# A change to a kernel

A Trainium2 kernel in raw Bass. Each change is traced through the code before it is run; then its result is given, and at the end why.

## The inputs

From the reference program:

~~~python
D_MODEL = 1024
BATCH = 1
SEQ = 1024
DEPTH = 1
PLE_DIM = 256
GDN_HEADS = 4
GDN_HEAD_DIM = 128
GDN_WIDTH = GDN_HEADS * GDN_HEAD_DIM
GDN_CONV = 4
GDN_CHUNK = 64
SB_HEADS = 8
SB_HEAD_DIM = 64
SB_WIDTH = SB_HEADS * SB_HEAD_DIM
SB_BLOCK = 128
D_MIX = GDN_WIDTH + SB_WIDTH
IN_COLS = 4 * GDN_WIDTH + 2 * GDN_HEADS + 3 * SB_WIDTH
N_GROUPS = 8
EXPERTS_PER_GROUP = 8
N_EXPERTS = N_GROUPS * EXPERTS_PER_GROUP
TOP_K = 2
D_EXPERT = D_MODEL // 4
MOE_BLOCK = 128
EPS = 1e-6
kernel_name = 'hybrid_gdn_stickbreak_hmoe_block'
_drawn_inputs = setup_inputs
def setup_inputs(seed: int = 0) -> dict:
    key = jax.random.key(seed)
    ks = jax.random.split(key, 22)
    f32 = jnp.float32
    def normal(k, shape, scale):
        return jax.random.normal(k, shape, f32) * scale
    def gain(k, shape):
        return 1.0 + 0.02 * jax.random.normal(k, shape, f32)
    return {
        'x': normal(ks[0], (BATCH, SEQ, D_MODEL), 1.0),
        'p': normal(ks[1], (DEPTH, BATCH, SEQ, PLE_DIM), 1.0),
        'ln_mix': gain(ks[2], (DEPTH, D_MODEL)),
        'w_in': normal(ks[3], (DEPTH, D_MODEL, IN_COLS), D_MODEL ** -0.5),
        'conv_w': normal(ks[4], (DEPTH, GDN_CONV, 3 * GDN_WIDTH), GDN_CONV ** -0.5),
        'a_log': jnp.log(jax.random.uniform(ks[5], (DEPTH, GDN_HEADS), f32, 1.0, 16.0)),
        'dt_bias': normal(ks[6], (DEPTH, GDN_HEADS), 0.1),
        'gdn_norm_w': gain(ks[7], (DEPTH, GDN_HEAD_DIM)),
        'sb_norm_w': gain(ks[8], (DEPTH, SB_HEAD_DIM)),
        'w_out': normal(ks[9], (DEPTH, D_MIX, D_MODEL), D_MIX ** -0.5),
        'ln_moe': gain(ks[10], (DEPTH, D_MODEL)),
        'w_router_group': normal(ks[11], (DEPTH, D_MODEL, N_GROUPS), D_MODEL ** -0.5),
        'b_router_group': normal(ks[12], (DEPTH, N_GROUPS), 0.01),
        'w_router_expert': normal(ks[13], (DEPTH, D_MODEL, N_EXPERTS), D_MODEL ** -0.5),
        'b_router_expert': normal(ks[14], (DEPTH, N_EXPERTS), 0.01),
        'w_expert_gate': normal(ks[15], (DEPTH, N_EXPERTS, D_MODEL, D_EXPERT), D_MODEL ** -0.5),
        'w_expert_up': normal(ks[16], (DEPTH, N_EXPERTS, D_MODEL, D_EXPERT), D_MODEL ** -0.5),
        'w_expert_down': normal(ks[17], (DEPTH, N_EXPERTS, D_EXPERT, D_MODEL), D_EXPERT ** -0.5),
        'ln_ple': gain(ks[18], (DEPTH, D_MODEL)),
        'w_ple_gate': normal(ks[19], (DEPTH, D_MODEL, D_MODEL), D_MODEL ** -0.5),
        'w_ple_proj': normal(ks[20], (DEPTH, PLE_DIM, D_MODEL), PLE_DIM ** -0.5),
        'ln_final': gain(ks[21], (D_MODEL,)),
    }
def setup_inputs(seed=0):
    import zlib
    import numpy as np
    out = dict(_drawn_inputs(seed))
    spreads = {}
    factors = {'a_log': 5.089,
     'dt_bias': 8.0,
     'gdn_norm_w': 5.471,
     'sb_norm_w': 3.176,
     'ln_moe': 3.077,
     'b_router_group': 6.598,
     'b_router_expert': 6.183,
     'ln_ple': 8.0,
     'ln_final': 2.748}
    for name, (base, spread) in spreads.items():
        noise = np.random.default_rng([zlib.crc32(name.encode()), seed]).standard_normal(out[name].shape)
        drawn = base * np.exp(spread * noise) if base else spread * noise
        out[name] = jnp.asarray(drawn.astype(out[name].dtype))
    for name, factor in factors.items():
        out[name] = (out[name] * factor).astype(out[name].dtype)
    return out
~~~

## The kernel

This version passes the check below. Parts that the changes do not touch are left out, as marked.

~~~python
import numpy as np
import concourse.bass as bass
from concourse import mybir
from contextlib import ExitStack
F32 = mybir.dt.float32
BF16 = mybir.dt.bfloat16
I32 = mybir.dt.int32
U32 = mybir.dt.uint32
ALU = mybir.AluOpType
ACT = mybir.ActivationFunctionType
AX = mybir.AxisListType
ds = bass.ds
P = 128
SEQ, D = 1024, 1024
NT = SEQ // P
KT = D // P
GH, GD, CONV = 4, 128, 4
GW = GH * GD
SH, SD = 8, 64
# ... lines 20 to 29 left out
NG, EPG, NE, DE, PLE = 8, 8, 64, 256, 256
EPS = 1e-6
# ... lines 32 to 44 left out
def stage_front(nc, A, S):
    x, w_in = A["x"], A["w_in"][0]
# ... lines 47 to 52 left out
    ident, v_sb, mx = S["ident"], S["v_sb"], S["mx"]
# ... lines 54 to 59 left out
    with ExitStack() as ctx:
        sb = lambda n, s, d=F32: ctx.enter_context(nc.sbuf_tensor(n, s, d))
        pb = lambda n, s, d=F32: ctx.enter_context(nc.psum_tensor(n, s, d))
        sems = []
        def sem(n):
            sems.append(nc.alloc_semaphore(n))
            return sems[-1]
# ... lines 67 to 71 left out
        y_sb = sb("y_sb", [P, 2, SEQ])
# ... lines 73 to 94 left out
        x_sb = mx
        z_sb = mx[:, 0:NT // 2, :].rearrange("p a (b n) -> p (a b) n", b=2)
        xn = [row_b[:, s].rearrange("p n m -> p (n m)")[:, 0:D] for s in range(2)]
# ... lines 98 to 129 left out
        with nc.Block() as block:
            @block.sync
            def _(sp):
# ... lines 133 to 212 left out
            def _(pe):
                def transposes(t):
                    pe.wait_ge(xn_done, t + 1)
                    if t >= 2:
                        pe.wait_ge(hT_done, t - 1)
                    for k in range(KT):
                        last = pe.transpose(pst[t % 2][:, k, :], xn[t % 2][:, k::KT], ident[:])
                    last.then_inc(tr_done, 1)
                def project(ct, half):
                    s = ct % 2
                    if half == 0:
                        pe.wait_ge(w_in_sem[s], 16 * (ct // 2 + 1))
                        if ct >= 2:
                            pe.wait_ge(ch_copied, ct - 1)
                    pe.wait_ge(hT_done, NT // 2 if ct == 0 and half == 0 else NT)
                    c = slice(half * 512, half * 512 + 512)
                    for k in range(KT):
                        last = pe.matmul(ps[s][:, c], w_ct[:, s, k, :], hT[:, k, c], start=k == 0, stop=k == KT - 1)
                    if half:
                        last.then_inc(ch_done, 1)
# ... lines 233 to 292 left out
            def _(act):
# ... lines 294 to 357 left out
            def _(dve):
# ... lines 359 to 384 left out
                step = [0]
# ... lines 386 to 469 left out
            def _(pool):
                pool.memset(neghalf[:], -0.5).then_inc(nh_done, 1)
                pool.wait_ge(nh_done, 1)
                for t in range(NT):
                    pool.wait_ge(ss_done, t + 1)
                    pool.tensor_scalar(rsx[:, t:t + 1], ssx[:, t:t + 1], 1.0 / D, EPS, ALU.mult, ALU.add).then_inc(ms_done, 1)
                    pool.wait_ge(ms_done, t + 1)
                    pool.tensor_tensor(rsx[:, t:t + 1], rsx[:, t:t + 1], neghalf[:], ALU.pow).then_inc(rs_done, 1)
                for c in range(NT):
                    hs = slice(c * GH, (c + 1) * GH)
                    pool.wait_ge(mat_done, c + 1)
                    pool.affine_select(out=decay_qk[:, hs], in_=decay_qk[:, hs], compare_op=ALU.is_ge, fill=0.0, base=0,
                                       pattern=[[0, GH], [1, P]], channel_multiplier=-1)
                    pool.affine_select(out=decay_kk[:, hs], in_=decay_kk[:, hs], compare_op=ALU.is_gt, fill=0.0, base=0,
                                       pattern=[[0, GH], [1, P]], channel_multiplier=-1).then_inc(sel_done, 1)
# ... lines 485 to 488 left out
def stage_mixers(nc, A, S):
    ident, masks, dmask = S["ident"], S["masks"], S["dmask"]
# ... lines 491 to 495 left out
    v_sb, mx, x_diag = S["v_sb"], S["mx"], S["x_diag"]
# ... lines 497 to 499 left out
    with ExitStack() as ctx:
        sb = lambda n, s, d=F32: ctx.enter_context(nc.sbuf_tensor(n, s, d))
        pb = lambda n, s, d=F32: ctx.enter_context(nc.psum_tensor(n, s, d))
        sem = lambda n: ctx.enter_context(nc.semaphore(n))
# ... lines 504 to 524 left out
        passed = sem("passed")
        pool_step = sem("pool_step")
        qk_done, vt_done, kt_done, xt_done, XT_ok = (sem(n) for n in ("qk_done", "vt_done", "kt_done", "xt_done", "XT_ok"))
# ... lines 528 to 544 left out
        with nc.Block() as block:
            @block.sync
            def _(sp):
# ... lines 548 to 573 left out
            def _(pe):
# ... lines 575 to 586 left out
                def transposes(i, k):
                    t, c0, c1 = STRIPS[k]
                    pe.wait_ge(w_done, i * NS + (k + 3))
                    pe.wait_ge(ev_done, i * NS + (k + 1))
                    for b in range((c1 - c0) // P):
                        last = pe.transpose(TB[k % 2][:, b * P:(b + 1) * P], wt[:, k % 3, b * P:(b + 1) * P], ident[:])
                    last.then_inc(tr_done, 1)
# ... lines 594 to 690 left out
            def _(act):
                flat = lambda x: x[:].rearrange("p h n -> p (h n)")
# ... lines 693 to 741 left out
            def _(dve):
# ... lines 743 to 831 left out
            def _(pool):
# ... lines 833 to 878 left out
def tiles_skewed(e, step):
    step(0, 0, 0, True, False)
    with e.Fori(0, NT // 2 - 1) as j:
        step(2 * j + 1, 1, j, False, False)
        step(2 * j + 2, 0, j + 1, False, False)
    step(NT - 1, 1, NT // 2 - 1, False, True)
def stage_output_projection(nc, A, S):
    ident, mx, lg_sb = (S[n] for n in ("ident", "mx", "lg_sb"))
# ... lines 887 to 892 left out
    with ExitStack() as ctx:
        sb = lambda n, s, d=F32: ctx.enter_context(nc.sbuf_tensor(n, s, d))
        pb = lambda n, s, d=F32: ctx.enter_context(nc.psum_tensor(n, s, d))
        sem = lambda n: ctx.enter_context(nc.semaphore(n))
        x_sb = sb("o_x", [P, 2, D])
        nh = sb("o_nh", [P, SH])
# ... lines 899 to 907 left out
        p_h = pb("p_h", [P, KT, P])
        p_x = pb("p_x", [P, 2, 512])
# ... lines 910 to 917 left out
        passed = sem("o_passed")
# ... lines 919 to 921 left out
        with nc.Block() as block:
            @block.sync
            def _(sp):
# ... lines 925 to 945 left out
            def _(pool):
# ... lines 947 to 960 left out
                def step(t, s, half_t, first, last):
                    if not last:
                        heads_rms(t + 1, 1 - s)
                    if first:
                        pool.wait_ge(gs_sum, 1)
                        pool.tensor_scalar(gss[:], gss[:], 1.0 / GD, EPS, ALU.mult, ALU.add).then_inc(gs_step, 1)
                        pool.wait_ge(gs_step, 1)
                        pool.tensor_tensor(gss[:], gss[:], nh[:, 0:GH], ALU.pow).then_inc(gs_ok, 1)
                    row_rms(t, s)
# ... lines 970 to 972 left out
            def _(act):
# ... lines 974 to 992 left out
                def step(t, s, half_t, first, last):
                    if not first:
                        if not last:
                            head_squares(t + 1, 1 - s, t)
                        h_copy(t - 1)
                    if not last:
                        copy_g(t + 1, 1 - s)
                        copy_s(t + 1, 1 - s)
                    h_squares(t, s)
# ... lines 1002 to 1010 left out
            def _(dve):
# ... lines 1012 to 1027 left out
                def biases(t):
                    dve.wait_ge(r_done, t + 1)
                    dve.tensor_tensor(lg_sb[:, ds(t, 1), :].rearrange("p a n -> p (a n)"), p_r[:], b_r[:], ALU.add).then_inc(lg_ok, 1)
                def gated_last():
                    g = row(NT - 1, slice(0, GW))
                    dve.wait_ge(gsq_ok, 1)
                    dve.tensor_reduce(gss[:], hsq[:, 0:GW].rearrange("p (h n) -> p h n", h=GH), AX.X, ALU.add).then_inc(gs_sum, 1)
                    dve.wait_ge(gs_ok, 1)
                    dve.tensor_tensor(g.rearrange("p (h n) -> p h n", h=GH), g.rearrange("p (h n) -> p h n", h=GH),
                                      gss[:].unsqueeze(2).to_broadcast([P, GH, GD]), ALU.mult).then_inc(gz_step, 1)
# ... lines 1038 to 1064 left out
            def _(pe):
# ... lines 1066 to 1078 left out
                def project(s, k0):
                    for half in range(2):
                        for k in range(k0, k0 + HK):
                            last = pe.matmul(p_x[:, half, :], mT[:, s, k, :], w_o[:, k, half * 512:half * 512 + 512],
                                             start=k == 0, stop=k == KT - 1)
                    if k0:
                        last.then_inc(mm_done, 1)
# ... lines 1086 to 1097 left out
                def step(t, s, half_t, first, last):
                    pe.wait_ge(gT_ok, t + 1)
                    if not first:
                        pe.wait_ge(x_ok, t)
                    project(s, 0)
                    if first:
                        turn_s(0, True)
                    else:
                        h_transposes(t - 1, 1 - s)
                    if not last:
                        if t == NT - 2:
                            pe.wait_ge(g_ok, 1)
                        turn_g(t + 1, False)
                        turn_s(t + 1, False)
                    pe.wait_ge(sT_ok, t + 1)
                    project(s, HK)
                    if not first:
                        route(t - 1)
# ... lines 1116 to 1122 left out
def stage_route(nc, A, S):
    lg, gates, onehot, rank, npass = (S[n] for n in ("lg_sb", "gates", "onehot", "rank", "npass"))
    with ExitStack() as ctx:
        sb = lambda n, s, d=F32: ctx.enter_context(nc.sbuf_tensor(n, s, d))
        pb = lambda n, s, d=F32: ctx.enter_context(nc.psum_tensor(n, s, d))
        sem = lambda n: ctx.enter_context(nc.semaphore(n))
# ... lines 1129 to 1137 left out
        before = sb("before", [P, P], BF16)
# ... lines 1139 to 1143 left out
        with nc.Block() as block:
            @block.gpsimd
            def _(pool):
                pool.iota(i8[:], pattern=[[1, NG]], base=-NG, channel_multiplier=0, allow_small_or_imprecise_dtypes=True).then_inc(g_ok, 1)
                pool.iota(i64[:], pattern=[[1, NE]], base=0, channel_multiplier=0, allow_small_or_imprecise_dtypes=True).then_inc(g_ok, 1)
                pool.memset(ones[:], 1.0).then_inc(g_ok, 1)
                pool.memset(before[:], 1.0).then_inc(g_ok, 1)
                pool.wait_ge(g_ok, 4)
                pool.affine_select(out=before[:], in_=before[:], compare_op=ALU.is_gt, fill=0.0, base=0,
                                   pattern=[[1, P]], channel_multiplier=-1).then_inc(g_ok, 1)
            @block.scalar
            def _(act):
                act.wait_ge(v, 2)
                act.activation(ge[:], gd[:], ACT.Exp).then_inc(a, 1)
                act.wait_ge(v, E2)
                act.activation(e2[:], m2[:], ACT.Exp).then_inc(a, 1)
            @block.vector
            def _(dve):
# ... lines 1162 to 1211 left out
            def _(pe):
                pe.wait_ge(v, HOT)
                pe.wait_ge(g_ok, 5)
                for t in range(NT):
                    pe.matmul(ps_rank[:, t, :], before[:], hot[:, t, :], start=True, stop=t == 0)
                    for u in range(t):
                        pe.matmul(ps_rank[:, t, :], ones[:], hot[:, u, :], start=False, stop=u == t - 1)
                for t in range(NT):
                    last = pe.matmul(ps_cnt[:], ones[:], hot[:, t, :], start=t == 0, stop=t == NT - 1)
                last.then_inc(pe_ok, 1)
E2, HOT = 14, 25
NPAIR = NE // 2
def load_gate_up(sp, A, S, x, s):
    dst = S["w_gu"][:, s].rearrange("p (e a n) -> p e a n", e=2, a=2)
    for e in range(2):
# ... lines 1227 to 1233 stand in the diff
    wdn = A["w_expert_down"][0].rearrange("e (p c) d -> e p (c d)", c=2)
    NP, NPS, NL = NPAIR, NPAIR // 2, NPAIR // 2 - 1
    with ExitStack() as ctx:
        sb = lambda n, s, d=F32: ctx.enter_context(nc.sbuf_tensor(n, s, d))
        pb = lambda n, s, d=F32: ctx.enter_context(nc.psum_tensor(n, s, d))
        sem = lambda n: ctx.enter_context(nc.semaphore(n))
# ... lines 1240 to 1247 stand in the diff
        token_at = sb("token_at", [P, 2], I32)
        row_at = sb("row_at", [P, 2], I32)
        xg = sb("xg", [P, 2, D])
        xT = sb("xT", [P, 2, KT, P])
        sg = sb("sg", [P, DE])
        hs = sb("hs", [P, DE])
        hT = sb("hTe", [P, 2, P])
        ys = sb("ys", [P, 2, D])
        p_x = pb("pe_x", [P, KT, P])
        p_y = pb("pe_y", [P, D])
# ... lines 1258 to 1264 stand in the diff
        pset, vset, token_ok, row_ok, ple_in = sem("e_pset"), sem("e_vset"), sem("token_ok"), sem("row_ok"), sem("ple_in")
        passed = sem("e_passed")
        hot_ok, tab_pe, tab_step, tab_ok = sem("hot_ok"), sem("tab_pe"), sem("tab_step"), sem("tab_ok")
        xt_done, xT_ok, gu_done, sg_ok, hs_ok, ht_done, hT_ok, y_done, ys_ok = (sem(n) for n in (
            "xt_done", "xT_ok", "gu_done", "sg_ok", "ehs_ok", "ht_done", "hTe_ok", "y_done", "ys_ok"))
        def pairs(e, first, body, last):
            first()
            with e.Fori(0, NL) as j:
# ... lines 1273 to 1275 left out
        def passes(e, one_pass):
            n = e.value_load(npass[0:1, 0:1], min_val=1, max_val=SEQ // CAP)
            with e.Fori(0, n) as b:
                one_pass(b)
            return n
        with nc.Block() as block:
            @block.sync
            def _(sp):
                def load_down(x, s):
                    for e in range(2):
                        sp.dma_start(w_d[:, s, e].rearrange("p c d -> p (c d)"),
                                     wdn[ds(x * 2 + e, 1)].rearrange("a p n -> p (a n)")).then_inc(dn_in[s], 16)
                load_down(0, 0)
                load_down(1, 1)
                def one_pass(b):
                    with sp.Fori(0, NL) as j:
                        for s in range(2):
                            x = (b * (NP - 2) + j * 2 + (2 + s)) % NP
                            sp.wait_ge(gu_done, b * NP + j * 2 + (s + 2))
                            load_gate_up(sp, A, S, x, s)
                            sp.wait_ge(y_done, b * NP + j * 2 + (s + 2))
# ... lines 1297 to 1304 stand in the diff
                          allow_small_or_imprecise_dtypes=True).then_inc(pset, 1)
                for k in range(2):
                    pool.iota(choice[:, 0, :, k], pattern=[[2 * P, NT]], base=k + 1, channel_multiplier=2,
                              allow_small_or_imprecise_dtypes=True).then_inc(pset, 1)
                    pool.iota(choice[:, 1, :, k], pattern=[[P, NT]], base=1, channel_multiplier=1,
                              allow_small_or_imprecise_dtypes=True).then_inc(pset, 1)
                pool.memset(xg[:], 0.0).then_inc(pset, 1)
                pool.memset(row_at[:], int(FAR)).then_inc(pset, 1)
                pool.memset(ys[:], 0.0).then_inc(pset, 1)
                pool.wait_ge(pset, 8)
                for s in range(2):
                    pool.indirect_dma_start(out=y_d, out_offset=bass.IndirectOffsetOnAxis(ap=row_at[:, s:s + 1].bitcast(U32), axis=0),
                                            in_=ys[:, s, :], in_offset=None,
                                            bounds_check=2 * SEQ - 1, oob_is_err=False).then_inc(y_out[s], 16)
                def gather(col, s, n):
                    pool.sem_inc(passed, 1)
                    pool.tensor_copy(token_at[:, s:s + 1], tab[:, 1, ds(col, 1)]).then_inc(token_ok, 1)
                    pool.wait_ge(token_ok, n + 1)
                    pool.sem_inc(passed, 1)
# ... lines 1324 to 1326 left out
                def scatter(col, s, n, nth):
                    pool.wait_ge(y_out[s], nth * 16 + 16)
                    pool.sem_inc(passed, 1)
                    pool.tensor_copy(row_at[:, s:s + 1], tab[:, 0, ds(col, 1)]).then_inc(row_ok, 1)
                    pool.wait_ge(row_ok, n + 1)
                    pool.wait_ge(ys_ok, n + 2)
                    pool.sem_inc(passed, 1)
                    pool.indirect_dma_start(out=y_d, out_offset=bass.IndirectOffsetOnAxis(ap=row_at[:, s:s + 1].bitcast(U32), axis=0),
                                            in_=ys[:, s, :], in_offset=None,
                                            bounds_check=2 * SEQ - 1, oob_is_err=False).then_inc(y_out[s], 16)
                def one_pass(b):
# ... lines 1338 to 1340 left out
                    pool.wait_ge(xt_done, b * NP + 1)
                    gather(column(0), 0, b * NP)
                    gather(column(1), 1, b * NP + 1)
                    def body(q, s, j, r):
                        pool.wait_ge(xt_done, b * NP + q + 1)
                        gather(column(q + 1), r, b * NP + q + 1)
                        scatter(column(q - 1), r, b * NP + q - 1, b * NPS + j)
                    def last():
# ... lines 1349 to 1357 stand in the diff
                    pe.wait_ge(xg_in[s], nth * 16 + 16)
                    pe.wait_ge(xT_ok, n + 1)
                    pe.sem_inc(passed, 1)
                    for k in range(KT):
                        last = pe.transpose(p_x[:, k, :], xg[:, s, k::KT], ident[:])
                    last.then_inc(xt_done, 1)
                def gate_up(s, n, loads):
                    wv = w_gu[:, s].rearrange("p (e a k f) -> p e a k f", e=2, a=2, k=KT)
                    pe.wait_ge(gu_in[s], loads * 64)
                    pe.wait_ge(xT_ok, n + 2)
# ... lines 1368 to 1372 left out
                    last.then_inc(gu_done, 1)
# ... lines 1374 to 1389 left out
                def one_pass(b):
# ... lines 1391 to 1407 left out
                    def last():
                        gate_up(1, n0 + (NP - 1), b * NL + NPS)
                        down(0, n0 + (NP - 2), b * NL + NPS)
                        hidden(n0 + (NP - 1))
                        down(1, n0 + (NP - 1), b * NL + NPS)
                    pairs(pe, first, body, last)
                pe.sem_inc(xt_done, 1)
                pe.sem_inc(gu_done, 1)
                pe.sem_inc(ht_done, 1)
# ... lines 1417 to 1422 stand in the diff
                    with act.Fori(0, NPS) as j:
                        for r in range(2):
                            n = b * NP + j * 2 + r
                            act.wait_ge(gu_done, n + 2)
                            act.wait_ge(hs_ok, n + 1)
                            act.activation(sg[:], p_gu[:, 0:DE], ACT.Silu).then_inc(sg_ok, 1)
                            act.wait_ge(ht_done, n + 2)
                            act.wait_ge(y_done, n + 1)
# ... lines 1431 to 1439 stand in the diff
                dve.sem_inc(hs_ok, 1)
                dve.sem_inc(ys_ok, 1)
                dve.wait_ge(pset, 8)
                for k in range(2):
                    for a in range(2):
                        dve.tensor_tensor(val[:, k, a], onehot[:, k], choice[:, a, :, k].unsqueeze(2).to_broadcast([P, NT, NE]),
                                          ALU.mult).then_inc(vset, 1)
                dve.wait_ge(vset, 4)
                def take(s, n):
                    dve.wait_ge(xt_done, n + 2)
                    dve.tensor_copy(xT[:, s], p_x[:]).then_inc(xT_ok, 1)
                def combine(n):
                    dve.wait_ge(sg_ok, n + 1)
                    dve.wait_ge(ht_done, n + 1)
                    dve.tensor_tensor(hs[:], sg[:], p_gu[:, DE:], ALU.mult).then_inc(hs_ok, 1)
                def give(s, n, nth):
                    dve.wait_ge(y_done, n + 2)
                    dve.wait_ge(y_out[s], nth * 16 + 16)
                    dve.tensor_copy(ys[:, s], p_y[:]).then_inc(ys_ok, 1)
                def table(b):
# ... lines 1460 to 1464 left out
                    dve.tensor_scalar(rank[:], rank[:], -float(CAP), None, ALU.add).then_inc(tab_step, 1)
                    dve.wait_ge(tab_pe, b + 1)
                    dve.tensor_scalar(empty[:], p_tab[:], 0.0, FAR, ALU.is_equal, ALU.mult).then_inc(tab_step, 1)
                    dve.wait_ge(tab_step, b * 3 + 2)
                    dve.scalar_tensor_tensor(tabf[:], p_tab[:], -1.0, empty[:], ALU.add, ALU.add).then_inc(tab_step, 1)
                    dve.wait_ge(tab_step, b * 3 + 3)
                    for s in range(2):
                        dve.wait_ge(y_out[s], b * (NPS * 16) + 16)
# ... lines 1473 to 1475 left out
                def one_pass(b):
# ... lines 1477 to 1479 left out
                    def first():
                        combine(n0)
                        take(1, n0 + 1)
                    def body(q, s, j, r):
                        combine(n0 + q)
                        give(r, n0 + q - 1, b * NPS + j)
                        take(r, n0 + q + 1)
                    def last():
                        combine(n0 + (NP - 1))
                        give(0, n0 + (NP - 2), b * NPS + NL)
# ... lines 1490 to 1682 stand in the diff
         "rows_d": dram("rows_d", [3 * TH, P]),
         "lb_d": dram("lb_d", [TH, NBLK, BS, BS]), "xb_d": dram("xb_d", [TH, NBLK, BS, BS]), "h_d": dram("h_d", [SEQ, D]), "y_d": dram("y_d", [2 * SEQ, D])}
    with ExitStack() as whole:
        def keep(stack, name, shape, dtype=F32):
            S[name] = stack.enter_context(nc.sbuf_tensor(name, shape, dtype))
        keep(whole, "ident", [P, P])
        keep(whole, "mx", [P, NT, D])
        late = whole.enter_context(ExitStack())
# ... lines 1691 to 1693 left out
        S["z_in"] = [late.enter_context(nc.semaphore(f"z_in{s}")) for s in range(2)]
        for name in ("wo_in", "nw_in", "wo_ok", "small_in"):
            S[name] = late.enter_context(nc.semaphore(name))
        with ExitStack() as mixing:
# ... lines 1698 to 1708 left out
            for name in ("chunk_in", "head_in"):
                S[name] = [mixing.enter_context(nc.semaphore(f"{name}{s}")) for s in range(2)]
            for name in ("mask_in", "dmask_in"):
                S[name] = mixing.enter_context(nc.semaphore(name))
# ... lines 1713 to 1716 left out
        S["w_g"] = S["w_gu"][:, 0].rearrange("p (k n) -> p k n", k=KT)
        S["gu_in"] = [whole.enter_context(nc.semaphore(f"gu_in{s}")) for s in range(2)]
        keep(whole, "lnp", [P, KT])
        with ExitStack() as moe:
            keep(moe, "onehot", [P, 2, NT, NE])
            keep(moe, "rank", [P, 2, NT])
            keep(moe, "npass", [P, 1], I32)
            keep(moe, "lg_sb", [P, NT, NG + NE])
# ... lines 1725 to 1732 stand in the diff
    nc = bacc.Bacc("TRN2", target_bir_lowering=False, num_devices=1)
    arrays, A = {}, {}
    for name, a in {**inputs, **shape_constants()}.items():
        a = np.ascontiguousarray(a)
        arrays[f"in_{name}"] = a
        A[name] = nc.dram_tensor(f"in_{name}", a.shape, mybir.dt.from_np(a.dtype), kind="ExternalInput").ap()
    A["out"] = nc.dram_tensor("out_0", (1, SEQ, D), F32, kind="ExternalOutput").ap()
# ... lines 1740 to 1742 left out
~~~

## The check

Each version is built for the chip and then run in the instruction-level simulator with its race detector on. The run must end, and the outputs must be finite and agree with the reference within bounds. A version can fail by a data race, a semaphore race, a deadlock, NaN or inf, wrong values, a read of memory that it has not written, or a refusal by the build. The simulator fills memory that was never written with NaN and refuses most reads of bytes that still belong to an earlier tile. The race detector takes semaphore waits and drains, with what follows from them, as order. Queue order serves between TensorE's matmuls and transposes, except in the row-tile case below; on another engine it does not order a compute instruction's write after an earlier compute instruction's read, whatever the distance. It also counts as data races, when nothing orders them, two engines on one PSUM bank and 32-partition quadrant, reads included; two matmuls from different row tiles of one tiling mode into one bank and quadrant; and two Pool instructions in which different Q7 cores both read or both write the same 16 partitions, the cores being counted from each operand's start partition. A wait on an engine's compute instruction covers its earlier compute instructions. Most reads of SBUF or PSUM bytes last written under another tensor's name are refused, padding included.

## Change 1, to the kernel above

~~~diff
--- before.py
+++ after.py
@@ -1227,7 +1227,8 @@
         for a, name in enumerate(("w_expert_gate", "w_expert_up")):
             w = A[name][0].rearrange("e (p k) f -> e p (k f)", k=KT)
             sp.dma_start(dst[:, e, a], w[ds(x * 2 + e, 1)].rearrange("a p n -> p (a n)")).then_inc(S["gu_in"][s], 16)
-def stage_experts(nc, A, S):
+EARLY = 5
+def stage_experts_and_embedding(nc, A, S):
     onehot, rank, npass, ident = S["onehot"], S["rank"], S["npass"], S["ident"]
     h_d, y_d, w_gu, gu_in = S["h_d"], S["y_d"], S["w_gu"], S["gu_in"]
     w_g, lnp = S["w_g"], S["lnp"]
@@ -1240,8 +1241,9 @@
         w_d = sb("w_d", [P, 2, 2, 2, D])
         slot_id = sb("slot_id", [P, P])
         choice = sb("choice", [P, 2, NT, 2])
-        val = sb("val", [P, 2, 2, NT, NE])
-        at_slot = sb("at_slot", [P, 2, NT, P])
+        wide_tab = sb("wide_tab", [P, 4 * D])
+        val = wide_tab[:, 0:2 * D].rearrange("p (k a t e) -> p k a t e", k=2, a=2, t=NT)
+        at_slot = wide_tab[:, 2 * D:].rearrange("p (k t n) -> p k t n", k=2, t=NT)
         empty = sb("empty", [P, 2, NE])
         tabf = sb("tabf", [P, 2, NE])
         tab = sb("tab", [P, 2, NP], I32)
@@ -1258,7 +1260,31 @@
         p_gu = pb("pe_gu", [P, 2 * DE])
         p_h4 = pb("pe_h", [P, 4, P])
         p_h = p_h4[:, 0:2, :]
-        p_tab = pb("p_tab", [P, 2, NE])
+        p_tab4 = pb("p_tab", [P, 512])
+        p_tab = p_tab4[:, 0:2 * NE].rearrange("p (a e) -> p a e", a=2)
+        PT = PLE // P
+        free = w_gu[:, 1]
+        w_p = free[:, 0:PT * D].rearrange("p (k n) -> p k n", k=PT)
+        p_all = free[:, 2 * D:4 * D].rearrange("p (t c) -> p t c", t=NT)
+        lnf, sq, gt = free[:, 4 * D:5 * D], free[:, 5 * D:6 * D], free[:, 6 * D:7 * D]
+        pT = free[:, 7 * D:7 * D + 2 * PLE].rearrange("p (s k n) -> p s k n", s=2, k=PT)
+        e_sb = w_d[:].rearrange("p s e c d -> p (s e c d)").rearrange("p (t d) -> p t d", t=NT)
+        y_sb = wide_tab[:].rearrange("p (s k n) -> p s k n", s=2, k=2)
+        xn, fT, o_sb = xg, xT, ys
+        p_e = [p_gu[:], p_tab4[:]]
+        nh = sb("f_nh", [P, 1])
+        ss = sb("f_ss", [P, 2, 2])
+        gates, x_sb = S["gates"], S["mx"]
+        y_v = S["y_d"].rearrange("(t p k) n -> p t (k n)", p=P, k=2)
+        out_v = A["out"][0].rearrange("(t p) d -> p t d", p=P)
+        p_in, nh_ok = sem("f_p_in"), sem("f_nh_ok")
+        y_in, out_done = [sem("f_y_in0"), sem("f_y_in1")], [sem("out_done0"), sem("out_done1")]
+        pt_done, pT_ok, e_done, e_ok, wg_ok = (sem(n) for n in ("pt_done", "pT_ok", "e_done", "e_ok", "wg_ok"))
+        x2_step, x2_ok, s2_ok, r2_step, r2_ok, xn_ok, ft_done, fT_ok = (sem(n) for n in (
+            "x2_step", "x2_ok", "s2_ok", "r2_step", "r2_ok", "f_xn_ok", "f_xt_done", "f_xT_ok"))
+        g_done, gt_ok, ge_ok, x3_ok, s3_ok, r3_step, r3_ok, o_ok = (sem(n) for n in (
+            "g_done", "gt_ok", "ge_ok", "x3_ok", "s3_ok", "r3_step", "r3_ok", "o_ok"))
+        half = lambda x, h: x[:, h * 512:(h + 1) * 512]
         dn_in = [sem("dn_in0"), sem("dn_in1")]
         xg_in = [sem("xg_in0"), sem("xg_in1")]
         y_out = [sem("y_out0"), sem("y_out1")]
@@ -1297,8 +1323,26 @@
                             load_down(x, s)
                 n = passes(sp, one_pass)
                 sp.wait_ge(gu_done, n * NP)
+                sp.dma_start(lnp[:], A["ln_ple"][0].rearrange("(p k) -> p k", k=KT)).then_inc(ple_in, 16)
                 sp.dma_start(w_g, A["w_ple_gate"][0].rearrange("(p k) c -> p k c", k=KT)).then_inc(ple_in, 16)
-                sp.dma_start(lnp[:], A["ln_ple"][0].rearrange("(p k) -> p k", k=KT)).then_inc(ple_in, 16)
+                sp.wait_ge(gu_done, n * NP + 1)
+                sp.dma_start(p_all, A["p"][0, 0].rearrange("(t p) c -> p t c", p=P)).then_inc(p_in, 16)
+                sp.dma_start(w_p, A["w_ple_proj"][0].rearrange("(p k) c -> p k c", k=PT)).then_inc(p_in, 16)
+                sp.dma_start(lnf, A["ln_final"].unsqueeze(0).to_broadcast([P, D])).then_inc(p_in, 16)
+                def load_y(t):
+                    sp.dma_start(y_sb[:, t % 2].rearrange("p k n -> p (k n)"), y_v[:, t, :]).then_inc(y_in[t % 2], 16)
+                for s in range(2):
+                    sp.wait_ge(y_out[s], n * (NPS * 16) + 16)
+                load_y(0)
+                load_y(1)
+                for t in range(NT):
+                    if t + 2 < NT:
+                        sp.wait_ge(x2_ok, t + 1)
+                        load_y(t + 2)
+                    sp.wait_ge(o_ok, t + 1)
+                    sp.dma_start(out_v[:, t, :], o_sb[:, t % 2]).then_inc(out_done[t % 2], 16)
+                for s in range(2):
+                    sp.wait_ge(out_done[s], 16 * (NT // 2))
             @block.gpsimd
             def _(pool):
                 pool.iota(slot_id[:].rearrange("p (a n) -> p a n", a=2), pattern=[[0, 2], [1, CAP]], base=0, channel_multiplier=0,
@@ -1349,9 +1393,20 @@
                         scatter(column(NP - 2), 0, b * NP + (NP - 2), b * NPS + NL)
                         scatter(column(NP - 1), 1, b * NP + (NP - 1), b * NPS + NL)
                     pairs(pool, lambda: None, body, last)
-                n = passes(pool, one_pass)
-                for s in range(2):
-                    pool.wait_ge(y_out[s], n * (NPS * 16) + 16)
+                passes(pool, one_pass)
+                pool.memset(nh[:], -0.5).then_inc(nh_ok, 1)
+                pool.wait_ge(nh_ok, 1)
+                def rms(t, n, summed, mid, done):
+                    c = ss[:, t % 2, n:n + 1]
+                    pool.wait_ge(summed, t + 1)
+                    pool.tensor_scalar(c, c, 1.0 / D, EPS, ALU.mult, ALU.add).then_inc(mid, 1)
+                    pool.wait_ge(mid, t + 1)
+                    pool.tensor_tensor(c, c, nh[:], ALU.pow).then_inc(done, 1)
+                rms(0, 0, s2_ok, r2_step, r2_ok)
+                for t in range(NT):
+                    if t + 1 < NT:
+                        rms(t + 1, 0, s2_ok, r2_step, r2_ok)
+                    rms(t, 1, s3_ok, r3_step, r3_ok)
             @block.tensor
             def _(pe):
                 def tokens(s, n, nth):
@@ -1417,6 +1472,52 @@
                 pe.sem_inc(y_done, 1)
                 pe.wait_ge(pset, 8)
                 passes(pe, one_pass)
+                def turn_p(t):
+                    if t == 0:
+                        pe.wait_ge(p_in, 48)
+                    if t >= 2:
+                        pe.wait_ge(pT_ok, t - 1)
+                    for k in range(PT):
+                        last = pe.transpose(p_h4[:, t % 2 * PT + k, :], p_all[:, t, k::PT], ident[:])
+                    last.then_inc(pt_done, 1)
+                def embed(t):
+                    pe.wait_ge(pT_ok, t + 1)
+                    for h in range(2):
+                        if t >= 1:
+                            pe.wait_ge(e_ok, 2 * t - 1 + h)
+                        for k in range(PT):
+                            last = pe.matmul(p_e[h], pT[:, t % 2, k, :], half(w_p[:, k, :], h), start=k == 0, stop=k == PT - 1)
+                        last.then_inc(e_done, 1)
+                def turn_x(t):
+                    pe.wait_ge(xn_ok, t + 1)
+                    if t >= 1:
+                        pe.wait_ge(fT_ok, t)
+                    for k in range(KT):
+                        last = pe.transpose(p_x[:, k, :], xn[:, t % 2, k::KT], ident[:])
+                    last.then_inc(ft_done, 1)
+                def gate(t, h):
+                    pe.wait_ge(fT_ok, t + 1)
+                    if t >= 1:
+                        pe.wait_ge(gt_ok, 2 * t - 1 + h)
+                    for k in range(KT):
+                        last = pe.matmul(half(p_y, h), fT[:, t % 2, k, :], half(w_g[:, k, :], h), start=k == 0, stop=k == KT - 1)
+                    last.then_inc(g_done, 1)
+                turn_p(0)
+                turn_p(1)
+                for t in range(EARLY):
+                    embed(t)
+                    turn_p(t + 2)
+                turn_x(0)
+                pe.wait_ge(wg_ok, KT)
+                for t in range(NT):
+                    gate(t, 0)
+                    if t + 1 < NT:
+                        turn_x(t + 1)
+                    gate(t, 1)
+                    if t + EARLY < NT:
+                        embed(t + EARLY)
+                    if t + EARLY + 2 < NT:
+                        turn_p(t + EARLY + 2)
             @block.scalar
             def _(act):
                 def one_pass(b):
@@ -1431,9 +1532,55 @@
                             act.activation(hT[:], p_h, ACT.Copy).then_inc(hT_ok, 1)
                 act.sem_inc(hT_ok, 1)
                 passes(act, one_pass)
+                flat = lambda x: x.rearrange("p k n -> p (k n)")
+                def copy_p(t):
+                    act.wait_ge(pt_done, t + 1)
+                    if t >= 2:
+                        act.wait_ge(e_done, 2 * t - 2)
+                    act.activation(flat(pT[:, t % 2]), flat(p_h4[:, t % 2 * PT:t % 2 * PT + PT, :]), ACT.Copy).then_inc(pT_ok, 1)
+                def squares(t, n, summed):
+                    act.activation(sq, x_sb[:, t, :], ACT.Square, accum_out=ss[:, t % 2, n:n + 1]).then_inc(summed, 1)
+                def copy_x(t):
+                    act.wait_ge(ft_done, t + 1)
+                    act.activation(flat(fT[:, t % 2]), flat(p_x[:]), ACT.Copy).then_inc(fT_ok, 1)
+                def sigmoid(t, h):
+                    act.wait_ge(g_done, 2 * t + h + 1)
+                    if t >= 1:
+                        act.wait_ge(x3_ok, 2 * t - 1 + h)
+                    act.activation(half(gt, h), half(p_y, h), ACT.Sigmoid).then_inc(gt_ok, 1)
+                def first_squares(t):
+                    act.wait_ge(x2_ok, t + 1)
+                    if t >= 1:
+                        act.wait_ge(s2_ok, t)
+                    if t >= 2:
+                        act.wait_ge(s3_ok, t - 1)
+                        act.wait_ge(xn_ok, t - 1)
+                    squares(t, 0, s2_ok)
+                copy_p(0)
+                copy_p(1)
                 act.wait_ge(ple_in, 32)
                 for k in range(KT):
-                    act.activation(w_g[:, k, :], w_g[:, k, :], ACT.Copy, scale=lnp[:, k:k + 1])
+                    act.activation(w_g[:, k, :], w_g[:, k, :], ACT.Copy, scale=lnp[:, k:k + 1]).then_inc(wg_ok, 1)
+                    if k % 2 and k // 2 + 2 < EARLY + 2:
+                        copy_p(k // 2 + 2)
+                for t in range(KT // 2 + 2, EARLY + 2):
+                    copy_p(t)
+                first_squares(0)
+                copy_x(0)
+                for t in range(NT):
+                    if t + 1 < NT:
+                        first_squares(t + 1)
+                    sigmoid(t, 0)
+                    if t + 1 < NT:
+                        copy_x(t + 1)
+                    sigmoid(t, 1)
+                    if t + EARLY + 2 < NT:
+                        copy_p(t + EARLY + 2)
+                    act.wait_ge(x3_ok, 2 * t + 2)
+                    act.wait_ge(s2_ok, min(t + 2, NT))
+                    if t >= 2:
+                        act.wait_ge(o_ok, t - 1)
+                    squares(t, 1, s3_ok)
             @block.vector
             def _(dve):
                 dve.sem_inc(xT_ok, 1)
@@ -1490,193 +1637,47 @@
                         give(1, n0 + (NP - 1), b * NPS + NL)
                     pairs(dve, first, body, last)
                 passes(dve, one_pass)
-def stage_per_layer_embedding(nc, A, S):
-    ident, x_sb, gates, w_g = (S[n] for n in ("ident", "mx", "gates", "w_g"))
-    y_v = S["y_d"].rearrange("(t p k) n -> p t (k n)", p=P, k=2)
-    out_v = A["out"][0].rearrange("(t p) d -> p t d", p=P)
-    p_v = A["p"][0, 0].rearrange("(t p) c -> p t c", p=P)
-    PT = PLE // P
-    with ExitStack() as ctx:
-        sb = lambda n, s, d=F32: ctx.enter_context(nc.sbuf_tensor(n, s, d))
-        pb = lambda n, s, d=F32: ctx.enter_context(nc.psum_tensor(n, s, d))
-        sem = lambda n: ctx.enter_context(nc.semaphore(n))
-        w_p = sb("w_p", [P, PT, D])
-        lnf = sb("lnf", [P, D])
-        nh = sb("f_nh", [P, 1])
-        p_sb = sb("p_sb", [P, 2, PLE])
-        pT = sb("pT", [P, 2, PT, P])
-        y_sb = sb("y_sb7", [P, 2, 2, D])
-        sq = sb("f_sq", [P, D])
-        ss = sb("f_ss", [P, 2, 2])
-        xn = sb("f_xn", [P, 2, D])
-        xT = sb("f_xT", [P, 2, KT, P])
-        gt = sb("f_gt", [P, D])
-        o_sb = sb("o_sb", [P, 2, D])
-        p_x = pb("f_px", [P, KT, P])
-        p_g = pb("f_pg", [P, D])
-        p_e = pb("f_pe", [P, D])
-        p_p = pb("f_pp", [P, PT, P])
-        passed = sem("f_passed")
-        w_in, wp_in, nh_ok = sem("f_w_in"), sem("f_wp_in"), sem("f_nh_ok")
-        p_in = [sem("f_p_in0"), sem("f_p_in1")]
-        y_in, out_done = [sem("f_y_in0"), sem("f_y_in1")], [sem("out_done0"), sem("out_done1")]
-        x2_step, x2_ok, s2_ok, r2_step, r2_ok, xn_ok, xt_done, xT_ok = (sem(n) for n in (
-            "x2_step", "x2_ok", "s2_ok", "r2_step", "r2_ok", "f_xn_ok", "f_xt_done", "f_xT_ok"))
-        pt_done, pT_ok, g_done, e_done, gt_ok, ge_ok, x3_ok, s3_ok, r3_step, r3_ok, o_ok = (sem(n) for n in (
-            "pt_done", "pT_ok", "g_done", "e_done", "gt_ok", "ge_ok", "x3_ok", "s3_ok", "r3_step", "r3_ok", "o_ok"))
-        xrow = lambda t: x_sb[:, ds(t, 1), :].rearrange("p a n -> p (a n)")
-        with nc.Block() as block:
-            @block.sync
-            def _(sp):
-                def load_y(t, s):
-                    sp.dma_start(y_sb[:, s].rearrange("p k n -> p (k n)"), y_v[:, ds(t, 1), :].rearrange("p a n -> p (a n)")).then_inc(y_in[s], 16)
-                    sp.dma_start(p_sb[:, s], p_v[:, ds(t, 1), :].rearrange("p a n -> p (a n)")).then_inc(p_in[s], 16)
-                load_y(0, 0)
-                sp.dma_start(w_p[:], A["w_ple_proj"][0].rearrange("(p k) c -> p k c", k=PT)).then_inc(wp_in, 16)
-                sp.dma_start(lnf[:], A["ln_final"].unsqueeze(0).to_broadcast([P, D])).then_inc(w_in, 16)
-                load_y(1, 1)
-                sp.sem_inc(out_done[0], 16)
-                sp.sem_inc(out_done[1], 16)
-                def store(t, s):
-                    sp.wait_ge(o_ok, t + 1)
-                    sp.dma_start(out_v[:, ds(t, 1), :].rearrange("p a n -> p (a n)"), o_sb[:, s]).then_inc(out_done[s], 16)
-                with sp.Fori(0, NT // 2 - 1) as j:
-                    for s in range(2):
-                        sp.wait_ge(x2_ok, 2 * j + s + 1)
-                        sp.wait_ge(pt_done, 2 * j + s + 1)
-                        load_y(2 * j + s + 2, s)
-                        store(2 * j + s, s)
-                for s in range(2):
-                    store(NT - 2 + s, s)
-                for s in range(2):
-                    sp.wait_ge(out_done[s], 16 * (NT // 2 + 1))
-            @block.gpsimd
-            def _(pool):
-                pool.memset(nh[:], -0.5).then_inc(nh_ok, 1)
-                pool.wait_ge(nh_ok, 1)
-                def rms(t, s, n, summed, mid, done):
-                    c = ss[:, s, n:n + 1]
-                    pool.wait_ge(summed, t + 1)
-                    pool.sem_inc(passed, 1)
-                    pool.tensor_scalar(c, c, 1.0 / D, EPS, ALU.mult, ALU.add).then_inc(mid, 1)
-                    pool.wait_ge(mid, t + 1)
-                    pool.tensor_tensor(c, c, nh[:], ALU.pow).then_inc(done, 1)
-                rms(0, 0, 0, s2_ok, r2_step, r2_ok)
-                with pool.Fori(0, NT // 2 - 1) as j:
-                    for s in range(2):
-                        rms(2 * j + s + 1, 1 - s, 0, s2_ok, r2_step, r2_ok)
-                        rms(2 * j + s, s, 1, s3_ok, r3_step, r3_ok)
-                rms(NT - 1, 1, 0, s2_ok, r2_step, r2_ok)
-                rms(NT - 2, 0, 1, s3_ok, r3_step, r3_ok)
-                rms(NT - 1, 1, 1, s3_ok, r3_step, r3_ok)
-            @block.scalar
-            def _(act):
-                def before(t, s, first):
-                    act.wait_ge(x2_ok, t + 1)
-                    if not first:
-                        act.wait_ge(s2_ok, t)
-                    act.sem_inc(passed, 1)
-                    act.activation(sq[:], xrow(t), ACT.Square, accum_out=ss[:, s, 0:1]).then_inc(s2_ok, 1)
-                    act.wait_ge(pt_done, t + 1)
-                    act.activation(pT[:, s].rearrange("p k n -> p (k n)"), p_p[:].rearrange("p k n -> p (k n)"), ACT.Copy).then_inc(pT_ok, 1)
-                    act.wait_ge(xt_done, t + 1)
-                    act.activation(xT[:, s].rearrange("p k n -> p (k n)"), p_x[:].rearrange("p k n -> p (k n)"), ACT.Copy).then_inc(xT_ok, 1)
-                def after(t, s, first):
-                    act.wait_ge(g_done, t + 1)
-                    if not first:
-                        act.wait_ge(x3_ok, t)
-                    act.activation(gt[:], p_g[:], ACT.Sigmoid).then_inc(gt_ok, 1)
-                    act.wait_ge(x3_ok, t + 1)
-                    act.wait_ge(s2_ok, NT if isinstance(t, int) and t == NT - 1 else t + 2)
-                    act.sem_inc(passed, 1)
-                    act.activation(sq[:], xrow(t), ACT.Square, accum_out=ss[:, s, 1:2]).then_inc(s3_ok, 1)
-                def step(t, s, half_t, first, last):
-                    if not last:
-                        before_next(t, s)
-                    after(t, s, first)
-                def before_next(t, s):
-                    if not (isinstance(t, int) and t == 0):
-                        act.wait_ge(s3_ok, t)
-                    before(t + 1, 1 - s, False)
-                before(0, 0, True)
-                tiles_skewed(act, step)
-            @block.vector
-            def _(dve):
-                def combine(t, s, nth):
-                    dve.wait_ge(y_in[s], nth * 16 + 16)
-                    dve.scalar_tensor_tensor(xrow(t), y_sb[:, s, 0], gates[:, 0, ds(t, 1)], xrow(t), ALU.mult, ALU.add).then_inc(x2_step, 1)
+                def take_e(t):
+                    for h in range(2):
+                        dve.wait_ge(e_done, 2 * t + h + 1)
+                        dve.tensor_copy(half(e_sb[:, t, :], h), p_e[h]).then_inc(e_ok, 1)
+                def mix(t):
+                    dve.wait_ge(y_in[t % 2], 16 * (t // 2 + 1))
+                    dve.scalar_tensor_tensor(x_sb[:, t, :], y_sb[:, t % 2, 0], gates[:, 0, t:t + 1], x_sb[:, t, :], ALU.mult, ALU.add).then_inc(x2_step, 1)
                     dve.wait_ge(x2_step, t + 1)
-                    dve.scalar_tensor_tensor(xrow(t), y_sb[:, s, 1], gates[:, 1, ds(t, 1)], xrow(t), ALU.mult, ALU.add).then_inc(x2_ok, 1)
+                    dve.scalar_tensor_tensor(x_sb[:, t, :], y_sb[:, t % 2, 1], gates[:, 1, t:t + 1], x_sb[:, t, :], ALU.mult, ALU.add).then_inc(x2_ok, 1)
+                def norm(t):
                     dve.wait_ge(r2_ok, t + 1)
-                    if not (isinstance(t, int) and t < 2):
-                        dve.wait_ge(xt_done, t - 1)
-                    dve.tensor_scalar(xn[:, s], xrow(t), ss[:, s, 0:1], None, ALU.mult).then_inc(xn_ok, 1)
-                def embed(t, s):
-                    dve.wait_ge(gt_ok, t + 1)
-                    dve.wait_ge(e_done, t + 1)
-                    dve.tensor_tensor(gt[:], gt[:], p_e[:], ALU.mult).then_inc(ge_ok, 1)
-                    dve.wait_ge(ge_ok, t + 1)
-                    dve.tensor_tensor(xrow(t), xrow(t), gt[:], ALU.add).then_inc(x3_ok, 1)
-                def finish(t, s, nth):
+                    if t >= 2:
+                        dve.wait_ge(ft_done, t - 1)
+                    dve.tensor_scalar(xn[:, t % 2], x_sb[:, t, :], ss[:, t % 2, 0:1], None, ALU.mult).then_inc(xn_ok, 1)
+                def add_e(t):
+                    for h in range(2):
+                        dve.wait_ge(gt_ok, 2 * t + h + 1)
+                        dve.wait_ge(e_ok, 2 * t + h + 1)
+                        dve.tensor_tensor(half(gt, h), half(gt, h), half(e_sb[:, t, :], h), ALU.mult).then_inc(ge_ok, 1)
+                        dve.wait_ge(ge_ok, 2 * t + h + 1)
+                        dve.tensor_tensor(half(x_sb[:, t, :], h), half(x_sb[:, t, :], h), half(gt, h), ALU.add).then_inc(x3_ok, 1)
+                def finish(t):
                     dve.wait_ge(r3_ok, t + 1)
-                    dve.wait_ge(out_done[s], nth * 16 + 16)
-                    dve.scalar_tensor_tensor(o_sb[:, s], xrow(t), ss[:, s, 1:2], lnf[:], ALU.mult, ALU.mult).then_inc(o_ok, 1)
-                dve.wait_ge(w_in, 16)
-                combine(0, 0, 0)
-                combine(1, 1, 0)
-                embed(0, 0)
-                with dve.Fori(0, NT // 2 - 1) as j:
-                    combine(2 * j + 2, 0, j + 1)
-                    finish(2 * j, 0, j)
-                    embed(2 * j + 1, 1)
-                    combine(2 * j + 3, 1, j + 1)
-                    finish(2 * j + 1, 1, j)
-                    embed(2 * j + 2, 0)
-                finish(NT - 2, 0, NT // 2 - 1)
-                embed(NT - 1, 1)
-                finish(NT - 1, 1, NT // 2 - 1)
-            @block.tensor
-            def _(pe):
-                def transposes(t, s, first, nth):
-                    pe.wait_ge(p_in[s], nth * 16 + 16)
-                    if not first:
-                        pe.wait_ge(pT_ok, t)
-                    for k in range(PT):
-                        last = pe.transpose(p_p[:, k, :], p_sb[:, s, k::PT], ident[:])
-                    last.then_inc(pt_done, 1)
-                    pe.wait_ge(xn_ok, t + 1)
-                    if not first:
-                        pe.wait_ge(xT_ok, t)
-                    for k in range(KT):
-                        last = pe.transpose(p_x[:, k, :], xn[:, s, k::KT], ident[:])
-                    last.then_inc(xt_done, 1)
-                def gate(t, s, half):
-                    c = slice(half * 512, half * 512 + 512)
-                    for k in range(KT):
-                        last = pe.matmul(p_g[:, c], xT[:, s, k, :], w_g[:, k, c], start=k == 0, stop=k == KT - 1)
-                    if half:
-                        last.then_inc(g_done, 1)
-                def project(t, s):
-                    for half in range(2):
-                        c = slice(half * 512, half * 512 + 512)
-                        for k in range(PT):
-                            last = pe.matmul(p_e[:, c], pT[:, s, k, :], w_p[:, k, c], start=k == 0, stop=k == PT - 1)
-                    last.then_inc(e_done, 1)
-                def step(t, s, half_t, first, last):
-                    pe.wait_ge(xT_ok, t + 1)
-                    pe.wait_ge(pT_ok, t + 1)
-                    if not first:
-                        pe.wait_ge(gt_ok, t)
-                    gate(t, s, 0)
-                    if not last:
-                        transposes(t + 1, 1 - s, False, half_t + s)
-                    gate(t, s, 1)
-                    if not first:
-                        pe.wait_ge(ge_ok, t)
-                    project(t, s)
-                pe.wait_ge(wp_in, 16)
-                transposes(0, 0, True, 0)
-                tiles_skewed(pe, step)
+                    if t >= 2:
+                        dve.wait_ge(out_done[t % 2], 16 * (t // 2))
+                    dve.scalar_tensor_tensor(o_sb[:, t % 2], x_sb[:, t, :], ss[:, t % 2, 1:2], lnf, ALU.mult, ALU.mult).then_inc(o_ok, 1)
+                for t in range(EARLY - 1):
+                    take_e(t)
+                mix(0)
+                norm(0)
+                take_e(EARLY - 1)
+                mix(1)
+                norm(1)
+                for t in range(NT):
+                    add_e(t)
+                    if t + EARLY < NT:
+                        take_e(t + EARLY)
+                    if t + 2 < NT:
+                        mix(t + 2)
+                        norm(t + 2)
+                    finish(t)
 def build_program(nc, A):
     dram = lambda n, s: nc.dram_tensor(n, s, F32, kind="Internal").ap()
     S = {"qkv_d": dram("qkv_d", [3 * GW, SEQ]), "sqk_d": dram("sqk_d", [2 * SW, SEQ]), "z_d": dram("z_d", [SEQ, GW]),
@@ -1725,8 +1726,7 @@
             stage_output_projection(nc, A, S)
             late.close()
             stage_route(nc, A, S)
-            stage_experts(nc, A, S)
-        stage_per_layer_embedding(nc, A, S)
+            stage_experts_and_embedding(nc, A, S)
 def kernel(**inputs):
     import concourse.bacc as bacc
     from concourse.bass_utils import run_bass_kernel_spmd
~~~

### Trace

1. Hunks in order.
   - `stage_experts` becomes `stage_experts_and_embedding`, and `EARLY = 5` is new.
   - `val` and `at_slot` become views of one `wide_tab`.
   - `p_tab` becomes a view of a full-bank `p_tab4`. The embedding buffers become views: slot 1 of `w_gu` (`w_p`, `p_all`, `lnf`, `sq`, `gt`, `pT`), `w_d` (`e_sb`), `wide_tab` (`y_sb`), `xg`, `xT`, `ys`. PSUM `p_h4`, `p_gu`, `p_tab4`, `p_x` and `p_y` are shared. New semaphores are added.
   - SP: `lnp` and `w_g` swap order; loads of p, `w_p`, `lnf`, `y_sb` and the output stores are added.
   - Pool: its wait on `y_out` goes; `rms` is added.
   - PE: `turn_p`, `embed`, `turn_x`, `gate`.
   - ACT: `copy_p`, squares, `copy_x`, sigmoid; `wg_ok` is added to the scaling.
   - DVE: `take_e`, `mix`, `norm`, `add_e`, `finish`. The old stage and its call are removed.

2. View sizes. `val` is 2*2*8*64 = 2048 = 2D and `at_slot` is 2*8*128 = 2048, filling `4 * D`. `w_gu[:, 1]` holds 2*2*8*256 = 8192 = 8D columns. `w_p` takes 0..2D, `p_all` 8*256 = 2D up to 4D, `lnf`, `sq` and `gt` run to 7D, and `pT` takes 2*2*128 = 512 more. They are disjoint and fit. `e_sb` is 8D, the size of `w_d`. `y_sb` is 4D. PSUM: `pe_x` 2 banks, `pe_y` 2, `pe_gu` 1, `pe_h` 1, `p_tab` 1, so 7 of 8. SBUF loses a whole stage's buffers and gains only `nh` and `ss`.

3. Is slot 0 of `w_gu` free when `w_g` arrives? `pe.sem_inc(gu_done, 1)` starts the count at 1, so `gu_done >= n * NP` means n*NP-1 gate_ups are complete. The only one outstanding is the last, `gate_up(1, n0 + (NP - 1), ...)`, on slot 1. Then `gu_done, n * NP + 1` covers that one before `p_all`, `w_p` and `lnf` are loaded. ACT's last trip waits `gu_done, n + 2` with n = b*NP + NP - 1, the same full count, so `sq`, `gt` and `pT` writes follow it. Outstanding weight loads: each slot has 1 + n*NL, and the last gate_up waits b*NL + NPS = n*NL + 1 of them. Both slots are free.

4. `y_sb` over `val` and `at_slot`: SP waits `y_out` at n*NPS*16 + 16 on both slots. Each last scatter waits `ys_ok`, which comes from DVE `give`, after DVE's `tab_pe, b + 1`. That puts the last PE table read and the DVE writes before `load_y(0)`. The y_d writes are complete by the same wait. The lost Pool wait on `y_out` is carried by this SP wait. Later, `load_y(t + 2)` waits `x2_ok, t + 1`, after both `mix` reads.

5. `e_sb` over `w_d`: DVE's last `give(1, ...)` waits `y_done` = n*NP + 1, every down. `xn` over `xg`: DVE's last `take` waits `xt_done` n*NP + 1, every transpose. `fT` over `xT`: ACT has the full `gu_done`. `o_sb` over `ys`: `finish(0)` follows `mix(0)`, whose `y_in` load was issued after both `y_out` waits. Each reuse has its wait, and each name is the same underlying tensor.

6. PSUM bank by bank. `p_e`: embed(t), half h, waits `e_ok, 2 * t - 1 + h`. For t=1, h=0 that is 1, the first copy of tile 0; for h=1 it is 2. The halves lie in separate banks (`p_gu`, `p_tab4`), so a DVE read of one never meets a write of that one. `p_y`: the halves are 512 fp32 each, one bank apiece; gate(t, h) waits `gt_ok, 2 * t - 1 + h`, likewise exact. `p_x`: turn_x(t) waits `fT_ok, t`, the preceding copy. These three are clean.

7. `p_h4` is `[P, 4, P]` fp32: 4*128*4 = 2048 bytes per partition, exactly one bank. `turn_p` writes `p_h4[:, t % 2 * PT + k, :]`: even t columns 0..255, odd t columns 256..511. This is double buffering inside one bank. Do the PE write of one half and the ACT read of the other ever lack order?
   - Trip t=0: PE waits `p_in, 48`, writes slots 0 and 1, and raises `pt_done` to 1.
   - Trip t=1: `if t >= 2` is false, so there is no wait at all. PE goes straight on to write slots 2 and 3.
   - ACT `copy_p(0)`: only `act.wait_ge(pt_done, t + 1)` = 1, then it reads `p_h4[:, 0:2, :]`.

   Nothing makes turn_p(1) wait for copy_p(0), nor copy_p(0) for `pt_done` 2. Both touch all 128 partitions, hence all four quadrants, of the same bank.

8. Does another wait close it? Between turn_p(0) and turn_p(1) PE executes nothing. ACT's earlier waits all belong to the expert passes. So the pair is unordered on every schedule. It is also likely in actual time: ACT wakes on `pt_done` just as PE starts the second pair of transposes. The Trainium skill's PSUM page says two engines in one bank and quadrant collide even on disjoint columns, reads against writes included, and that guarding must be by bank × quadrant, not by address.

9. The steady state repeats it. turn_p(2) waits `pT_ok, 1`, which covers copy_p(0) only. copy_p(1), reading slots 2 and 3, waits `pt_done, 2` and may be running while turn_p(2) writes slots 0 and 1. turn_p(3) waits `pT_ok, 2`, again leaving copy_p(2) free to overlap. The guard is right for bytes and one short for the bank.

10. Deadlock check. embed(4) needs `e_ok` 7 and 8, from take_e(3), which DVE issues before `mix(0)`. turn_p(6) needs `pT_ok` 5. copy_p(6) waits `pt_done` 7 and `e_done` 10, both reached before turn_x(0). first_squares(0) then follows, `rms` gives `r2_ok`, `norm(0)` gives `xn_ok`, and turn_x(0) proceeds. take_e(4) sits after norm(0), and PE has already issued embed(4). No cycle.

11. Remaining places. `sq` reuse: first_squares(t+1) waits `s2_ok` t+1 and `s3_ok` t; the second square of t waits `s2_ok` min(t+2, 8). `ss[:, t % 2, 1]` reuse waits `o_ok, t - 1`, after finish(t-2). The in-place `w_g` scaling raises `wg_ok` to 8 and PE waits `KT`. `lnf` reaches DVE through PE's `p_in` 48 and then `e_done`. The deciding waits of `hidden` and `down` on `hT_ok` are left out; they are not needed for the finding.

12. Weighing: the reuse of expert buffers and the counts hold. The one fault is the `p_h4` bank, shared by PE transposes and ACT copies with no order, first between turn_p(1) and copy_p(0), on every run. The forecast is a data race in the form of a PSUM bank conflict.

Verdict before the run: it fails with a data race (chance of passing: 4 in 100).

### Result

The version failed with a data race.

~~~text
PsumBankConflict: PSUM bank conflict (core 0): Activation READ(pe_h) and the earlier PE WRITE(pe_h) both use PSUM bank 5, partitions 0-31, and nothing orders them: the earlier instruction is PE instruction #3332 and engine Activation is only synchronized with PE instructions through #3330.
Prior Instruction I-5609 :  PE Matmult out=[dt.float32@pe_h_set+384:[[512, 128], [1, 128]]] in=[dt.float32@ident_set:[[128, 128], [1, 128]], dt.float32@w_gu_set+10497:[[16384, 128], [2, 128]]] start_tensor_calc=True stop_tensor_calc=True is_transpose=True tile_size=(128, 128) tile_position=(0, 0)  update:S[pt_done]++1
Current Instruction I-5971 : ACT Activation wait:S[pt_done]>=1 out=[dt.float32@w_gu_set+15360:[[16384, 128], [1, 256]]] in=[dt.float32@pe_h_set:[[512, 128], [1, 256]], 0, 1, 0] func=ActivationFunctionType.Copy  update:S[pT_ok]++1
~~~

## Trying a fix

Steps 7 to 9 found this: `pe_h+384` is the last transpose of `turn_p(1)`, PE #3332, and I-5971 is `copy_p(0)`, synchronized only through #3330 by `pt_done>=1`. Each `turn_p(t)` from t = 1 must wait `pT_ok` t; that orders the steady state too.

~~~diff
--- before.py
+++ after.py
@@ -1476,6 +1476,6 @@
                     if t == 0:
                         pe.wait_ge(p_in, 48)
-                    if t >= 2:
-                        pe.wait_ge(pT_ok, t - 1)
+                    if t >= 1:
+                        pe.wait_ge(pT_ok, t)
                     for k in range(PT):
                         last = pe.transpose(p_h4[:, t % 2 * PT + k, :], p_all[:, t, k::PT], ident[:])
~~~

PE now enters the bank only after every earlier copy, and each copy already waits for its own transposes. The new risk is a deadlock: `turn_p(6)` needs `copy_p(5)`, which needs `e_done` 8 from `embed(3)`, issued earlier; `turn_p(7)` needs `copy_p(6)`, which needs `e_done` 10 from `embed(4)`, also earlier. No cycle appears. A fault hidden behind the first remains possible, chiefly at the reused expert buffers, but their printed waits hold. Chance of passing: 87 in 100.

The patched version passed the check.

The pass bears out the bank conflict and the deadlock reckoning; the patched version was not run on a chip. The patch cures the fault but gives up the overlap of `turn_p(t)` with `copy_p(t - 1)`. "must wait `pT_ok` t" is too strong: step 2 counts 7 of 8 banks, so odd tiles could take the eighth. "their printed waits hold" leans partly on left-out lines: `hidden` guards `pe_gu` before `embed(0)`.

## Why change 1 failed

The rule, in the check and on the Trainium skill's PSUM page, goes by bank and quadrant, not bytes. In the passing kernel one `p_p` was guarded by `pe.wait_ge(pT_ok, t)` from the second tile on, so each turn waited for the preceding copy. A chip would be harmed whenever the two overlap in time: that page measured PSUM_COLLISION and wrong reads even at disjoint columns.

The trace in hindsight. The forecast was right. Step 7 decided it, naming the very pair in the message; step 8 found no other wait between them. Step 9's further overlaps, `turn_p(2)` with `copy_p(1)` and `turn_p(3)` with `copy_p(2)`, agree with the code but were not run, since the check stopped at the first pair; the patched version orders them by the same wait.

Step 6 tested only order within the embedding. That `embed(0)` may overwrite `pe_gu` after `combine` rests on the left-out lines of `hidden`. Slot 0 in step 3 rests partly on left-out `gate_up` calls. Under the check, the patched version's pass settles both, along with the other reuses and the deadlock question of step 10, whose `turn_p(6)` now needs `pT_ok` 6 in place of 5.

To carry over. When a PSUM buffer becomes double-buffered, check that its halves lie in different banks (or quadrants); if they share both a bank and a quadrant, every access to one half by one engine must be ordered with every access to the other half by another engine, even though the columns are disjoint. Here a wait of the writer for the immediately preceding read gives that order.
